# A change to a kernel

A Trainium2 kernel in raw Bass. Each change is traced through the code before it is run; then its result is given, and at the end why.

## The inputs

From the reference program:

~~~python
D_MODEL = 1024
BATCH = 1
SEQ = 1024
DEPTH = 1
DEC_BATCH = 1
DEC_SEQ = 32
PAST_LEN = 128
CHUNK = 64
HEAD_DIM = 64
CONV_DIM = 256
CONV_K = 3
FOX_HEADS = 8
FOX_DIM = FOX_HEADS * HEAD_DIM
MEM_HEADS = 4
MEM_DIM = MEM_HEADS * HEAD_DIM
N_MEM = 256
MIX_DIM = CONV_DIM + FOX_DIM + MEM_DIM
IN_COLS = 3 * CONV_DIM + 3 * FOX_DIM + FOX_HEADS + MEM_DIM
D_FF = 2816
Q_BLOCK = 128
EPS = 1e-6
F32 = jnp.float32
kernel_name = 'hybrid_streaming_conv_fox_memory_step'
_drawn_inputs = setup_inputs
def setup_inputs(seed: int = 0) -> dict:
    key = jax.random.key(seed)
    ks = jax.random.split(key, 32)
    def nrm(k, shape, scale=1.0):
        return jax.random.normal(k, shape, F32) * scale
    def gain(k, n):
        return 1.0 + 0.02 * jax.random.normal(k, (DEPTH, n), F32)
    return {
        'x_prompt': nrm(ks[0], (BATCH, SEQ, D_MODEL)),
        'x_sample': nrm(ks[1], (DEC_BATCH, DEC_SEQ, D_MODEL)),
        'cache_fox_k': nrm(ks[2], (DEPTH, DEC_BATCH, PAST_LEN, FOX_HEADS, HEAD_DIM)),
        'cache_fox_v': nrm(ks[3], (DEPTH, DEC_BATCH, PAST_LEN, FOX_HEADS, HEAD_DIM)),
        'cache_fox_logf': jax.nn.log_sigmoid(2.0 + nrm(ks[4], (DEPTH, DEC_BATCH, PAST_LEN, FOX_HEADS), 0.5)),
        'state_conv': nrm(ks[5], (DEPTH, DEC_BATCH, CONV_K - 1, CONV_DIM)),
        'cache_mem_k': nrm(ks[6], (DEPTH, DEC_BATCH, N_MEM, MEM_HEADS, HEAD_DIM)),
        'cache_mem_v': nrm(ks[7], (DEPTH, DEC_BATCH, N_MEM, MEM_HEADS, HEAD_DIM)),
        'mem_prompt': nrm(ks[8], (BATCH, N_MEM, D_MODEL)),
        'norm_ffn1': gain(ks[9], D_MODEL),
        'w_ffn1_gate': nrm(ks[10], (DEPTH, D_MODEL, D_FF), D_MODEL ** -0.5),
        'w_ffn1_up': nrm(ks[11], (DEPTH, D_MODEL, D_FF), D_MODEL ** -0.5),
        'w_ffn1_down': nrm(ks[12], (DEPTH, D_FF, D_MODEL), D_FF ** -0.5),
        'norm_mix': gain(ks[13], D_MODEL),
        'w_in': nrm(ks[14], (DEPTH, D_MODEL, IN_COLS), D_MODEL ** -0.5),
        'b_forget': 2.0 + nrm(ks[15], (DEPTH, FOX_HEADS), 0.5),
        'conv_w': nrm(ks[16], (DEPTH, CONV_K, CONV_DIM), CONV_K ** -0.5),
        'conv_b': nrm(ks[17], (DEPTH, CONV_DIM), 0.02),
        'q_norm_fox': gain(ks[18], HEAD_DIM),
        'k_norm_fox': gain(ks[19], HEAD_DIM),
        'q_norm_mem': gain(ks[20], HEAD_DIM),
        'k_norm_mem': gain(ks[21], HEAD_DIM),
        'norm_mem': gain(ks[22], D_MODEL),
        'w_mem_kv': nrm(ks[23], (DEPTH, D_MODEL, 2 * MEM_DIM), D_MODEL ** -0.5),
        'w_out': nrm(ks[24], (DEPTH, MIX_DIM, D_MODEL), MIX_DIM ** -0.5),
        'norm_ffn2': gain(ks[25], D_MODEL),
        'w_ffn2_gate': nrm(ks[26], (DEPTH, D_MODEL, D_FF), D_MODEL ** -0.5),
        'w_ffn2_up': nrm(ks[27], (DEPTH, D_MODEL, D_FF), D_MODEL ** -0.5),
        'w_ffn2_down': nrm(ks[28], (DEPTH, D_FF, D_MODEL), D_FF ** -0.5),
        'norm_final': gain(ks[29], D_MODEL),
    }
def setup_inputs(seed=0):
    import zlib
    import numpy as np
    out = dict(_drawn_inputs(seed))
    spreads = {}
    factors = {'cache_fox_logf': 33.176,
     'norm_ffn1': 4.687,
     'conv_b': 34.477,
     'q_norm_fox': 48.733,
     'k_norm_fox': 7.917,
     'q_norm_mem': 8.0,
     'k_norm_mem': 11.071,
     'norm_mem': 2.786,
     'norm_ffn2': 7.963,
     'norm_final': 8.569,
     'state_conv': 3.53}
    for name, (base, spread) in spreads.items():
        noise = np.random.default_rng([zlib.crc32(name.encode()), seed]).standard_normal(out[name].shape)
        drawn = base * np.exp(spread * noise) if base else spread * noise
        out[name] = __import__('jax').numpy.asarray(drawn.astype(out[name].dtype))
    for name, factor in factors.items():
        out[name] = (out[name] * factor).astype(out[name].dtype)
    return out
~~~

## The kernel

This version passes the check below. Parts that the changes do not touch are left out, as marked.

~~~python
import concourse.bass as bass
import concourse.mybir as mybir
from concourse.alu_op_type import AluOpType as ALU
from contextlib import ExitStack, nullcontext
F32 = mybir.dt.float32
F32R = mybir.dt.float32r
BF16 = mybir.dt.bfloat16
ACT = mybir.ActivationFunctionType
AX = mybir.AxisListType
P = 128
EPS = 1e-6
MASKED = -1e30
EXP_LN_SET = "natural_log_exp_and_others"
SILU_SET = "silu_and_others"
def hybrid_step(nc, i, o):
# ... lines 16 to 23 left out
    FH = i["b_forget"].shape[1]
    FOX = FH * HD
    MEM = i["w_mem_kv"].shape[2] // 2
    T = SEQ + DEC
    KT = D // P
    PAIR = P // HD
    CHUNKS = [(0, 384), (384, 384), (768, T - 768)]
# ... lines 31 to 33 left out
    PT = SEQ // P
    NF = DFF // (2 * P)
    HALF, QC = T // 2, T // 4
# ... lines 37 to 44 left out
    with ctx:
        def sb(name, shape, dt=F32, scope=ctx):
            return scope.enter_context(nc.sbuf_tensor(name, shape, dt))
        def sem(name):
            return ctx.enter_context(nc.semaphore(name))
        PS = ctx.enter_context(nc.psum_tensor("banks", [P, 8 * 512], F32))
        def bank(b, n, rows=P):
            return PS[0:rows, 512 * b:512 * b + n]
# ... lines 53 to 59 left out
        whi = sb("w_hi", [P, 4, KT * P], F32R)
        wlo = sb("w_lo", [P, 4, KT * P], F32R)
        ident = sb("ident", [P, P])
        onesD = sb("ones_over_d", [P, P])
# ... lines 64 to 75 left out
        g1 = ExitStack()
        HH1 = sb("hforms1_hi", [P, 7, 4, QC], F32R, g1)
        HL1 = sb("hforms1_lo", [P, 7, 4, QC], F32R, g1)
        HH0 = sb("hforms0_hi", [P, 7, 4, QC], F32R, g1)
        HL0 = sb("hforms0_lo", [P, 7, 4, QC], F32R, g1)
        HH, HL = (HH0, HH1), (HL0, HL1)
        FT = sb("hforms_f32", [P, 2, 8, QC], F32, g1)
        nr = sb("ffn_rstd", [P, T], F32, g1)
        xst = sb("x_again", [P, 2, HALF], F32, g1)
# ... lines 85 to 90 stand in the diff
        cw = sb("m1_m5", [P, QC], F32, g1)
        cu2 = sb("m1_m6", [P, QC], F32, g1)
        g1.close()
        ax = ExitStack()
        KS1 = sb("k_hi_twice", [P, PAIR, KEYS], F32R, ax)
        KS2 = sb("k_lo_and_one", [P, PAIR, KEYS], F32R, ax)
        VO = sb("v_and_ones", [P, NT + 1, PAIR, P], F32, ax)
        ktok = sb("k_by_token", [P, NT, P], F32, ax)
        ax.close()
        xT = sb("xT", [P, KT, T])
# ... lines 101 to 104 left out
        sq2 = sb("ffn_squares", [P, 2, KT, QC], F32, g2)
        sb("rest_of_forms1", [P, 14 * 4 * QC - KT * T - 2 * KT * QC], F32, g2)
        g3 = ExitStack()
        xtoka = sb("x_by_token_a", [P, 5, D], F32, g3)
        g3.close()
        aca = sb("acts_a", [P, 7, 2, 2, HALF], F32R, g2)
        astg = sb("acts_f32", [P, 4, 2, HALF], F32, g2)
        acb = sb("acts_b", [P, 4, 2, 2, HALF], F32R, g2)
        g2.close()
        ms_ = ExitStack()
# ... lines 115 to 120 stand in the diff
        sb("beside_norm", [P, T], F32, n1s)
        nsq = sb("norm_squares", [P, KT, CN], F32, n1s)
        nsum = sb("norm_sum", [P, CN], F32, n1s)
# ... lines 124 to 126 left out
        n1s.close()
# ... lines 128 to 153 left out
        fs.close()
        PRT = sb("probsT", [P, 4, 512], F32, xs)
        junk = sb("scores_minusF", [P, SEQ], F32, xs)
        nF = sb("minusF", [P, PAIR, KEYS], F32, xs)
# ... lines 158 to 163 stand in the diff
        memh = sb("memT_hi", [P, KT, NMEM], F32R, ems)
        meml = sb("memT_lo", [P, KT, NMEM], F32R, ems)
        ems.close()
        mst = sb("mix_again", [P, 3, T], F32, es)
        es.close()
        memf = [b[:, 0:4 * NMEM].rearrange("p (k n) -> p k n", k=4) for b in (mixf, vT)]
        memtok = [raw[:, 3, :], memtok1[:, :]]
        ms_.close()
# ... lines 172 to 183 left out
        FFN = semaphores("ffn", "gate_loaded up_loaded gate_sums up_sums gate_hi up_hi gate_lo up_lo gate_sums_lo "
# ... lines 185 to 187 left out
        FNORM = semaphores("ffn_norm", "squares sums mean rough dve")
        NORM = {1: semaphores("norm", "squares sums mean taken rough dve hi lo")}
        fg = semaphores("forget", "wloaded wsplit proj dve act past turned copied stored")
        W = semaphores("w_mixer", "loaded hi lo")
        CONVS = semaphores("conv", "proj stored state_loaded act dve")
        A = semaphores("att", "ck_loaded cv_loaded minusF_loaded proj squares sums rough nrm vcopied cturned past khi kdve "
                       "qhi qlo tturned tcopied scores smax mturned mcopied keyed expd pv rough_sum mixed stored")
        s_init = sem("attention_constants")
        MIX = semaphores("mix", "stored loaded0 loaded1 loaded2 hi lo")
        OUT = semaphores("w_out", "loaded0 loaded1 loaded2 loaded3 hi lo done resid")
# ... lines 198 to 203 left out
        ATTEND = MIXER[ITER["conv"]:]
        NG = len(ATTEND)
# ... lines 206 to 213 left out
        def split3(eng, out, w_hi, w_lo, x_hi, x_lo, first, last, added=False):
            eng.matmul(out, w_hi, x_hi, start=first, stop=False, skip_group_check=added)
            eng.matmul(out, w_hi, x_lo, start=False, stop=False, skip_group_check=added)
            return eng.matmul(out, w_lo, x_hi, start=False, stop=last, skip_group_check=added)
# ... lines 218 to 220 left out
        PBANK = {"fox": [0, 1, 2, 3, 4, 5, 0, 1, 7], "mem": [0, 1, 2, 3, 4]}
        NORMED = {k: [n for n, u in enumerate(PROJ[k]) if u[0] != "v"] for k in PROJ}
        SUMS_IN = {"fox": {n: n - 1 for n in range(1, 7)}, "mem": {n: n - 1 for n in range(1, 5)}}
# ... lines 224 to 257 left out
        def key_blocks(kind):
            r = []
            for j in range(PAIR):
                for e, c in FULL[kind]:
                    lo = max(P * e, 512 * c) if kind == "fox" else 512 * c
# ... lines 263 to 274 left out
        BLOCKS = {k: key_blocks(k) for k in ("fox", "mem")}
# ... lines 276 to 279 left out
        SBANK = [2, 3, 6]
# ... lines 281 to 304 left out
        MBANK = 0
        DVE_SUMS = [(0, 1), (0, 1), (1,)]
        def sums_before(n, c):
# ... lines 308 to 313 stand in the diff
        XG = [(0, 1, 2), (3, 4), (5, 6, 7, 8)]
        XBANK = [0, 2, 0, 2, 0, 2, 0, 2, 0]
        LEAD = 8
# ... lines 317 to 319 left out
        NU, NS = NF + LEAD, 2 * NF
        FORMS_AT = [4 * kk + 2 for kk in range(4)]
# ... lines 322 to 348 left out
        DBANK = [6, 7, 0, 1, 2, 3, 4, 5]
        FRUNS = [(0,), (1, 2), (3, 4), (5, 6), (7,), (8,)]
        FBANK = [6, 0, 2, 4]
        FRUN = {t: r for r, ts in enumerate(FRUNS) for t in ts}
        def f_acts(r):
            return sum(2 * len(ts) + 2 for ts in FRUNS[:r])
        def f_dves(r):
            return sum(4 + 2 * len(ts) for ts in FRUNS[:r])
# ... lines 357 to 362 stand in the diff
            return aca[:, z_p] if z_p < 7 else acb[:, z_p - 7]
        @block.sync
        def _(sp):
            def load_x(c):
                for t in XG[c]:
                    s, n = TILES[t]
                    src = xp[s:s + n, :] if t < PT else xsm[:, :]
                    sp.dma_start(x_tokens(t, n), src).then_inc(x0[f"loaded{c}"], 16)
# ... lines 371 to 480 left out
            def load_mixer(v):
                kind, it = MIXER[v]
                src = {"conv": [(w_in, U0), (w_in, C0), (w_in, B0)], "fox": [(w_in, Q0), (w_in, K0), (w_in, V0)],
# ... lines 484 to 625 left out
        def _(pool):
# ... lines 627 to 642 left out
            def ffn(n):
                f = FFN
                for g, (z, dh) in enumerate(GROUPS):
                    for p in range(NF):
                        e = 4 * NF * n + NF * g + p
                        pool.wait_ge(f["wd_hi"], e + 1)
                        pool.tensor_tensor(wlo[:, e % 4, :], raw[:, e % 4, :], whi[:, e % 4, :].bitcast(F32), ALU.subtract)\
                            .then_inc(f["wd_lo"], 1)
# ... lines 651 to 694 left out
            for v in range(ITER["conv"] + 1, len(MIXER)):
                if v == len(MIXER) - ITER["mem"] + 1:
                    for h in range(2):
                        pool.wait_ge(mp["hi"], h + 1)
                        ks = slice(4 * h, 4 * h + 4)
# ... lines 700 to 709 left out
        def _(act):
# ... lines 711 to 728 left out
            def rough(sem_, at, ms, r0):
                act.activation(r0, ms, ACT.Ln, bias=epsc[0:ms.shape[0], 0:1]).then_inc(sem_, 1)
                act.wait_ge(sem_, at + 1)
                act.activation(r0, r0, ACT.Exp, scale=-0.5).then_inc(sem_, 1)
            def first_rough(n):
                N, w = NORM[n], CHUNKS[0][1]
                act.wait_ge(N["mean"], 1)
                act.activation(nsum[:, 0:w], bank(DBANK[0], w), ACT.Copy).then_inc(N["taken"], 1)
                act.wait_ge(N["taken"], 1)
                rough(N["rough"], 0, nsum[:, 0:w], nr0[:, 0:w])
            def norm_rough(n, c):
                N, w = NORM[n], CHUNKS[c][1]
                act.wait_ge(N["mean"], c + 1)
                act.wait_ge(N["dve"], 11 * c)
                rough(N["rough"], 2 * c, bank(MBANK + c, w), nr0[:, 0:w])
            def norm_hi(n, c, ks):
                N = NORM[n]
                s, w = CHUNKS[c]
                for k in ks:
                    act.wait_ge(N["dve"], 11 * c + 3 + k + 1)
                    act.activation(hh[:, k, s:s + w], hf[:, k % 4, 0:w], ACT.Copy).then_inc(N["hi"], 1)
# ... lines 750 to 759 left out
            def part_hi(which, u, part):
                f = FFN
                G, before = (GSLOT, 0) if which == "gate" else (USLOT, 4)
                r = raw[:, :, :].rearrange("p a (h n) -> p (a h) n", n=4 * P)
# ... lines 764 to 770 stand in the diff
                    src = r[:, at:at + 1, :]
                if part < 2 and u % NU:
                    act.wait_ge(f[f"{which}_done"], 7 * LAST[u - 1] + q + n)
                elif part >= 2 and which == "gate" and u % NU:
                    act.wait_ge(f["up_done"], 7 * LAST[u - 1] + q + n)
                elif part >= 2 and which == "up":
                    act.wait_ge(f["gate_done"], 7 * LAST[u] + q + n)
                act.activation(slots(whi, wxh, G[q], n), src, ACT.Copy).then_inc(f[f"{which}_hi"], 1)
            def first_copy(which, s, b0):
# ... lines 780 to 784 left out
                act.activation(ca[:, :], bank(b0, QC), ACT.Copy).then_inc(f[f"{which}_m1"], 1)
            def silu_11(s, b0):
# ... lines 787 to 790 left out
                act.activation(gq[:, s % 2, 0, :], bank(b0, QC), ACT.Silu).then_inc(f["silu"], 1)
# ... lines 792 to 796 left out
            def forms_hi(n, z, kk):
                f = FFN
                m = 8 * n + 4 * z + kk
                act.wait_ge(f["forms"], 6 * m + 6)
# ... lines 801 to 817 stand in the diff
                act.wait_ge(f[f"act_loaded{m % 4}"], 16 * (m // 4) + 16)
                if z:
                    act.wait_ge(f["down_done"], 4 * NF * n + NF + p + 1)
                elif p == 0:
                    act.wait_ge(f["up_done"], 7 * (NS * n + NS - LEAD))
                elif p == 7:
                    act.wait_ge(f["stored"], 16 * (NS * n + NS))
                act.activation(acts(p)[:, 0, :, :], astg[:, m % 4, :, :], ACT.Copy).then_inc(f["act_hi"], 1)
            def wd_hi(n, g, p):
# ... lines 827 to 835 left out
                act.activation(whi[:, e % 4, :], raw[:, e % 4, :], ACT.Copy).then_inc(f["wd_hi"], 1)
            def ffn(n, ready, weights_free, more_free):
# ... lines 838 to 856 stand in the diff
                more_free()
                part_hi("gate", u0, 4)
                half_rough(n, 2)
                half_rough(n, 3)
                nc.scalar.preload_act_table_set(SILU_SET)
                gate_before = None
                for w, (which, u, s, z, b0, first, last) in enumerate(PRODUCTS[n]):
# ... lines 864 to 943 left out
            def mix_hi(b):
                if b < KT - 1:
                    act.wait_ge(MIX[f"loaded{b % 3}"], 16 * (b // 3) + 16)
                    src = mst[:, b % 3, :]
                else:
                    act.wait_ge(A["mixed"], 18 * NG)
                    src = mixf[:, :]
                act.activation(hh[:, b, :], src, ACT.Copy).then_inc(MIX["hi"], 1)
            def attend(g):
# ... lines 953 to 979 left out
                def tokens(q):
# ... lines 981 to 983 left out
                    src = PS[0:n, 512 * b + at:512 * b + at + nt * P].rearrange("p (t n) -> p t n", t=nt)
# ... lines 985 to 987 left out
                    for j in range(PAIR):
                        mm = act.activation(VO[0:n, t0:t0 + nt, j, half_rows(j)], src[:, :, half_rows(j)], ACT.Copy)
# ... lines 990 to 1002 left out
                def exps(n):
# ... lines 1004 to 1008 left out
                    src = bank(SBANK[n % 3], w, kr)
# ... lines 1010 to 1072 left out
                done = 0
# ... lines 1074 to 1092 left out
            for g in range(NG):
                if ATTEND[g] == ("mem", 0):
                    act.wait_ge(mp["loaded"], 32)
                    for t in range(2):
                        if t:
                            act.wait_ge(mp["act"], t)
                        act.activation(memsq[:, :], memtok[t], ACT.Square, accum_out=tiny[:, t:t + 1]).then_inc(mp["act"], 1)
                    act.wait_ge(mp["dve"], 1)
                    rough(mp["act"], 2, tiny[:, 2:4], tiny[:, 14:16])
                attend(g)
# ... lines 1103 to 1109 stand in the diff
                    n = TILES[t][1]
                    act.wait_ge(fin["turned"], 2 * t + 2)
                    if r > 1 and x == 0:
# ... lines 1113 to 1122 left out
        def _(dve):
# ... lines 1124 to 1129 left out
            def rstd(sem_, at, ms, r0, r):
                dve.scalar_tensor_tensor(r, ms, EPS, r0, ALU.add, ALU.mult).then_inc(sem_, 1)
                dve.wait_ge(sem_, at + 1)
                dve.scalar_tensor_tensor(r, r, -0.5, r0, ALU.mult, ALU.mult).then_inc(sem_, 1)
                dve.wait_ge(sem_, at + 2)
                dve.scalar_tensor_tensor(r, r, 1.5, r0, ALU.add, ALU.mult).then_inc(sem_, 1)
                dve.wait_ge(sem_, at + 3)
            def chunk_sums(n, c):
# ... lines 1138 to 1144 left out
                dve.wait_ge(N["sums"], 3 * c + 2)
                if c:
                    dve.wait_ge(N["mean"], c)
                    dve.wait_ge(N["dve"], 3)
                dve.tensor_tensor(nsum[:, 0:w], nsq[:, 0, 0:w], nsq[:, 1, 0:w], ALU.add).then_inc(N["sums"], 1)
            def norm_rstd(n, c):
                N, w = NORM[n], CHUNKS[c][1]
                dve.wait_ge(N["rough"], 2 * c + 2)
# ... lines 1153 to 1156 left out
            def norm_chunk(n, c):
# ... lines 1158 to 1161 left out
                def lo(k):
                    dve.wait_ge(N["hi"], KT * c + k + 1)
                    dve.tensor_tensor(hl[:, k, s:s + w], hf[:, k % 4, 0:w], hh[:, k, s:s + w].bitcast(F32),
                                      ALU.subtract).then_inc(N["lo"], 1)
                for k in range(KT):
                    if KT * c + k >= 4:
                        dve.wait_ge(N["lo"], KT * c + k - 3)
                    dve.scalar_tensor_tensor(hf[:, k % 4, 0:w], xT[:, k, s:s + w], gain[:, n, k:k + 1],
                                             nrm[:, 0:w], ALU.mult, ALU.mult).then_inc(N["dve"], 1)
                    if k >= 2:
                        lo(k - 2)
# ... lines 1173 to 1179 stand in the diff
                S = f[f"{which}_sums"]
                other, j = ("up", u - 1) if which == "gate" else ("gate", u)
                if part == 0:
# ... lines 1183 to 1186 left out
                    dve.tensor_tensor(SS[:, 1, :], A21, A22, ALU.add).then_inc(S, 1)
                    dve.tensor_tensor(SS[:, 2, :], A11, A21, ALU.subtract).then_inc(S, 1)
                else:
                    dve.wait_ge(S, 4 * u + 1)
                    dve.tensor_tensor(SS[:, 0, :], SS[:, 1, :], A11, ALU.subtract).then_inc(S, 1)
# ... lines 1192 to 1198 stand in the diff
                at = quad + (0 if which == "gate" else 4)
                dve.wait_ge(f[f"{which}_hi"], 5 * u + (1, 3, 5)[part])
# ... lines 1201 to 1207 stand in the diff
                dve.tensor_tensor(slots(wlo, wxl, slot, 2), SS[:, 2 * part:2 * part + 2, :],
                                  slots(whi, wxh, slot, 2).bitcast(F32), ALU.subtract)\
                   .then_inc(f[f"{which}_sums_lo"], 1)
            def combine(which, s, b0, step):
                f = FFN
                C, D = f[f"{which}_c"], f[f"{which}_done"]
                X, Y, Z = (bank(b0 + b, QC) for b in range(3))
                out = gq[:, s % 2] if which == "gate" else actf
                if step == 0:
                    dve.wait_ge(f[f"{which}_m1"], s + 1)
                    dve.wait_ge(D, 7 * s + 2)
                    dve.tensor_tensor(cu2[:, :], ca[:, :], Y, ALU.add).then_inc(C, 1)
                elif step == 1:
                    dve.wait_ge(D, 7 * s + 3)
                    dve.tensor_tensor(cw[:, :], ca[:, :], Z, ALU.add).then_inc(C, 1)
                elif step == 2:
# ... lines 1224 to 1229 left out
                    dve.tensor_tensor(out[:, 3, :], cw[:, :], Y, ALU.add).then_inc(C, 1)
                elif step == 3:
                    dve.wait_ge(D, 7 * s + 6)
                    dve.wait_ge(C, 5 * s + 1)
                    dve.tensor_tensor(out[:, 1, :], cu2[:, :], Z, ALU.add).then_inc(C, 1)
                else:
                    dve.wait_ge(D, 7 * s + 7)
                    dve.tensor_tensor(out[:, 2, :], ca[:, :], Y, ALU.add).then_inc(C, 1)
            def multiply(s, b0, q):
                f = FFN
                if q == 0:
# ... lines 1241 to 1244 left out
                    dve.tensor_tensor(actf[:, 0, :], gq[:, s % 2, 0, :], bank(b0, QC), ALU.mult).then_inc(f["prod"], 1)
                    return
                dve.wait_ge(f["silu"], 4 * s + 4)
                dve.wait_ge(f["up_c"], 5 * s + {3: 3, 1: 4, 2: 5}[q])
# ... lines 1249 to 1256 stand in the diff
                dve.tensor_tensor(q[:, 0:2, :], q[:, 0:2, :], q[:, 2:4, :], ALU.add).then_inc(N["sums"], 1)
                dve.wait_ge(N["sums"], at + 2)
                dve.tensor_tensor(q[:, 4, :], q[:, 0, :], q[:, 1, :], ALU.add).then_inc(N["sums"], 1)
            def half_rstd(n, c):
                N = FNORM
                s = QC * c
# ... lines 1263 to 1269 stand in the diff
                s = HALF * z
                q = FT[:, m % 2]
                if a == 0:
# ... lines 1273 to 1275 left out
                    dve.wait_ge(FNORM["dve"], 12 * n + 6 * z + 6)
                    if z:
                        dve.wait_ge(f["again"], 16 * (4 * n + kk + 1))
                first, last = ((0, 7), (3, 5))[a]
                k = kk + 4 * a
# ... lines 1281 to 1287 stand in the diff
                F, at = FFN["forms"], 6 * m
                q = FT[:, m % 2]
                if part == 0:
# ... lines 1291 to 1298 left out
            def forms(n, z, kk):
                forms_normed(n, z, kk, 0)
                forms_normed(n, z, kk, 1)
                forms_sums(n, z, kk, 0)
                forms_sums(n, z, kk, 1)
            def forms_lo(n, z, kk, qs=(0, 7)):
                f = FFN
                m = 8 * n + 4 * z + kk
                dve.wait_ge(f["forms_hi"], m + 1)
                r = slice(*qs)
# ... lines 1309 to 1316 stand in the diff
                forms_lo(n, 0, 1)
                forms(n, 0, 3)
# ... lines 1319 to 1326 left out
            def add_down(n, g):
# ... lines 1328 to 1331 left out
                for e in range(8):
                    d, c = 4 * dh + e // 2, e % 2
                    s = HALF * z + QC * c
# ... lines 1335 to 1338 left out
                    dve.scalar_tensor_tensor(xT[:, d, s:s + QC], bank(DBANK[e], QC), 0.5, xT[:, d, s:s + QC],
                                             ALU.mult, ALU.add).then_inc(f["resid"], 1)
# ... lines 1341 to 1355 stand in the diff
                    if first:
                        part_lo(which, u, 1)
                        sums_lo(which, u, 1)
                        part_lo(which, u, 2)
                    combine(which, s, b0, 0)
                    combine(which, s, b0, 1)
                    if nxt and first:
                        sums(*nxt, 0)
# ... lines 1364 to 1482 left out
            def mix_lo(b):
                src = mst[:, b % 3, :] if b < KT - 1 else mixf[:, :]
                dve.wait_ge(MIX["hi"], b + 1)
                dve.tensor_tensor(hl[:, b, :], src, hh[:, b, :].bitcast(F32), ALU.subtract).then_inc(MIX["lo"], 1)
            def attend(g):
# ... lines 1488 to 1538 left out
                def mixed(x):
# ... lines 1540 to 1544 left out
                    dve.tensor_tensor(lt[l, 0:w], PS[l, b:b + w], lr[l, 0:w], ALU.mult).then_inc(A["mixed"], 1)
# ... lines 1546 to 1555 left out
                for m in range(NSQ[kind]):
# ... lines 1557 to 1560 left out
                    if kind == "mem" and it == 0 and m == 0:
                        dve.wait_ge(MIX["stored"], 16 * (ITER["conv"] + g))
# ... lines 1563 to 1579 left out
            for g in range(NG):
                if ATTEND[g] == ("mem", 0):
# ... lines 1582 to 1584 left out
                    rstd(mp["dve"], 1, tiny[:, 2:4], tiny[:, 14:16], tiny[:, 12:14])
                    for t in range(2):
                        dve.tensor_scalar(memtok[t], memtok[t], tiny[:, 12 + t:13 + t], None, ALU.mult)\
                           .then_inc(mp["scaled"], 1)
                attend(g)
# ... lines 1590 to 1601 stand in the diff
                at = f_dves(r)
                k = len(tiles)
                dve.wait_ge(fin["act"], f_acts(r) + 2 * k)
                if r:
                    dve.wait_ge(fin["dve"], at)
                dve.tensor_tensor(f_cols(r, 4), f_cols(r, 0), f_cols(r, 2), ALU.add).then_inc(fin["dve"], 1)
# ... lines 1608 to 1619 left out
        def _(pe):
            pe.wait_ge(s_const, 12)
            def x_turn(t):
# ... lines 1623 to 1628 left out
                for k in range(KT):
                    b = 512 * (XBANK[t] + k // 4) + P * (k % 4)
                    mm = pe.transpose(PS[:, b:b + n], x_tokens(t, n)[:, k * P:(k + 1) * P], ident[0:n, 0:n])
                    if k % 4 == 3:
                        mm.then_inc(x0["turned"], 1)
            def norm_mean(n, c):
                w = CHUNKS[c][1]
                if c not in DVE_SUMS[n]:
                    pe.wait_ge(NORM[n]["squares"], c + 1)
                    for k in range(KT):
                        mm = pe.matmul(bank(MBANK + c, w), onesD[:, :], nsq[:, k, 0:w], start=k == 0,
                                       stop=k == KT - 1)
                    mm.then_inc(NORM[n]["mean"], 1)
                    return
                pe.wait_ge(NORM[n]["sums"], sums_before(n, c) + 3)
                pe.matmul(bank(MBANK + c, w), onesD[:, :], nsum[:, 0:w], start=True, stop=True).then_inc(NORM[n]["mean"], 1)
            def product(b, block, x_hi, x_lo, s, w, fresh=None, steps=range(KT), between=lambda: None):
                for k in steps:
                    if k == SUMS_AT:
                        between()
                    if fresh:
                        n, c = fresh
                        pe.wait_ge(NORM[n]["lo"], KT * c + k + 1)
                    ks = slice(k * P, (k + 1) * P)
                    mm = split3(pe, bank(b, w), whi[:, block, ks], wlo[:, block, ks], x_hi[:, k, s:s + w],
                                x_lo[:, k, s:s + w], k == 0, k == KT - 1)
# ... lines 1655 to 1669 stand in the diff
                old = earlier(which, s)
                def ready(q):
                    if q in (0, 3, 6):
                        pe.wait_ge(f[f"{which}_lo"], 3 * u + 1 + q // 3)
                    elif q in (1, 4):
                        pe.wait_ge(f[f"{which}_sums_lo"], 2 * u + 1 + q // 4)
                    if old and q == 0:
                        pe.wait_ge(f["silu" if old[0] == "gate" else "prod"], 4 * old[2] + 1)
# ... lines 1678 to 1683 left out
                def part(q, kk):
                    w_hi, w_lo = slots(whi, wxh, G[q], 1), slots(wlo, wxl, G[q], 1)
                    pe.wait_ge(f["forms_lo"], 8 * n + 4 * z + kk + 1)
                    ks = slice(kk * P, (kk + 1) * P)
                    mm = split3(pe, bank(b0 + CHAIN[q], QC), w_hi[:, 0, ks], w_lo[:, 0, ks], HH[z][:, q, kk, :],
                                HL[z][:, q, kk, :], q < 3 and kk == 0, kk == 3, q >= 3)
                    if kk == 3:
                        mm.then_inc(D, 1)
# ... lines 1692 to 1703 left out
            def down_group(n, g):
# ... lines 1705 to 1713 left out
                for p in range(NF):
# ... lines 1715 to 1719 left out
                    for j in range(2):
                        first, last = p == 0 and j == 0, p == NF - 1 and j == 1
                        for x in (1, 2, 3, 4, 5, 6, 7, 0) if first and mean_first else range(8):
# ... lines 1723 to 1736 left out
                            mm = split3(pe, bank(DBANK[x], QC), whi[:, e % 4, ws], wlo[:, e % 4, ws],
# ... lines 1738 to 1741 left out
            def ffn(n):
                for w, (which, u, s, z, b0, first, last) in enumerate(PRODUCTS[n]):
                    pair_product(n, which, u, s, z, b0, w == 0)
                for g in range(4):
                    down_group(n, g)
# ... lines 1747 to 1755 left out
            def forget_gates():
                pe.wait_ge(fg["wsplit"], 6)
                for c, (s, w) in enumerate(CHUNKS):
                    consumed(ITER["conv"] - 1, c + 1)
                    for k in range(KT):
                        mm = split3(pe, bank(5 + c, w), wfh[:, k, :], wfl[:, k, :], hh[:, k, s:s + w],
# ... lines 1762 to 1792 left out
            def turn_memory():
                pe.wait_ge(mp["scaled"], 2)
                for k in range(KT):
                    for t in range(2):
                        b = 512 * TOK_BANK[k // 2] + NMEM * (k % 2) + t * P
                        mm = pe.transpose(PS[:, b:b + P], memtok[t][:, k * P:(k + 1) * P], ident[:, :])
                    if k % 2:
                        mm.then_inc(mp["turned"], 1)
            def attend(g):
# ... lines 1802 to 1858 left out
                def scores(n):
# ... lines 1860 to 1875 left out
                    for c in range(0, w, 512):
# ... lines 1877 to 1880 left out
                        if diag:
                            mm = pe.matmul(PS[0:rows, base + w - rows:base + w], identb[0:rows, 0:rows],
# ... lines 1883 to 1892 left out
                def turn_four(j, h):
# ... lines 1894 to 1905 left out
                    for t in range(4):
                        mm = turn_max(2 + PT * j + 4 * h + t, (2, 3, 7, 7)[2 * j + h], t * P)
                    mm.then_inc(A["mturned"], 1)
                def keyed(n):
                    j, kc, kr, vo, q0, w, ob, oc, first, last, diag = BLOCKS[kind][n]
# ... lines 1911 to 1920 left out
                    mm = pe.matmul(dst, KS2[:, j, kc:kc + kr], Q2[:, j, q0:q0 + w], start=False, stop=not diag)
                    if diag:
                        mm = pe.matmul(PS[0:kr, at:at + kr], maskb[0:kr, 0:kr], identb[0:kr, 0:kr], start=False, stop=True)
# ... lines 1924 to 1926 left out
                def last_v(steps):
                    s, w = span(kind, 8)
                    for k in steps:
                        if k == 0:
                            pe.wait_ge(A["smax"], 18 * g + 9)
                        mm = product(PBANK[kind][8], w_slot(v, 2), hh, hl, s, w, None, (k,))
                        if k == KT - 1:
                            mm.then_inc(A["proj"], 1)
                def weigh(n):
                    j, kc, kr, vo, q0, w, ob, oc, first, last, diag = BLOCKS[kind][n]
# ... lines 1937 to 1947 left out
                for n, (what, b, c) in enumerate(PROJ[kind]):
# ... lines 1949 to 1958 left out
                    sums = (lambda m=SUMS_IN[kind][n]: head_sums(m)) if n in SUMS_IN[kind] else (lambda: None)
# ... lines 1960 to 1998 left out
                for n in range(NB[kind] + 2):
# ... lines 2000 to 2011 left out
                    for h in range(2):
                        if n == TURN2[kind][h]:
# ... lines 2014 to 2038 stand in the diff
                pe.wait_ge(FFN["resid"], 58 + 2 * t if t < 4 else 64)
                if t >= 4:
                    pe.wait_ge(fin["dve"], f_dves(FRUN[t - 4]) + 4 + 2 * (t - 4 - FRUNS[FRUN[t - 4]][0]) + 2)
                for k in range(KT):
                    b = 512 * (FBANK[t % 4] + k // 4) + P * (k % 4)
                    mm = pe.transpose(PS[0:n, b:b + P], xT[:, k, s:s + n], ident[:, :])
                    if k % 4 == 3:
                        mm.then_inc(fin["turned"], 1)
# ... lines 2047 to 2072 left out
~~~

## The check

Each version is built for the chip and then run in the instruction-level simulator with its race detector on. The run must end, and the outputs must be finite and agree with the reference within bounds. A version can fail by a data race, a semaphore race, a deadlock, NaN or inf, wrong values, a read of memory that it has not written, or a refusal by the build. The simulator fills memory that was never written with NaN and refuses most reads of bytes that still belong to an earlier tile. The race detector takes semaphore waits and drains, with what follows from them, as order. Queue order serves between TensorE's matmuls and transposes, except in the row-tile case below; on another engine it does not order a compute instruction's write after an earlier compute instruction's read, whatever the distance. It also counts as data races, when nothing orders them, two engines on one PSUM bank and 32-partition quadrant, reads included; two matmuls from different row tiles of one tiling mode into one bank and quadrant; and two Pool instructions in which different Q7 cores both read or both write the same 16 partitions, the cores being counted from each operand's start partition. A wait on an engine's compute instruction covers its earlier compute instructions. Most reads of SBUF or PSUM bytes last written under another tensor's name are refused, padding included.

## Change 1, to the kernel above

~~~diff
--- before.py
+++ after.py
@@ -85,6 +85,11 @@
         SS = sb("w_sums", [P, 4, 4 * P], F32, g1)
         wxh = sb("w_more_hi", [P, 2, 4 * P], F32R, g1)
         wxl = sb("w_more_lo", [P, 2, 4 * P], F32R, g1)
+        ge = ExitStack()
+        sb("beside_first_sums", [P, 64], F32, ge)
+        SSE = sb("first_w_sums", [P, 4, 4 * P], F32, ge)
+        nre = sb("first_rstd", [P, HALF], F32, ge)
+        ge.close()
         gq = sb("silu_gate", [P, 2, 4, QC], F32, g1)
         actf = sb("act_f32", [P, 4, QC], F32, g1)
         ca = sb("m1", [P, QC], F32, g1)
@@ -115,6 +120,9 @@
         hh = sb("h_hi", [P, KT, T], F32R, ms_)
         hl = sb("h_lo", [P, KT, T], F32R, ms_)
         mixf = sb("mix_f32", [P, T], F32, ms_)
+        sqs = ExitStack()
+        sqe = sb("first_squares", [P, 2, KT, QC], F32, sqs)
+        sqs.close()
         vT = sb("vT", [P, T], F32, ms_)
         qT = sb("qT", [P, T], F32, ms_)
         n1s = ExitStack()
@@ -158,6 +166,7 @@
         xs.close()
         es = ExitStack()
         sb("beside_sums", [P, 2 * 512 + HD + 20], F32, es)
+        sb("beside_forms", [P, 140], F32, es)
         woh = sb("w_out_hi", [P, 4, D], F32R, es)
         wol = sb("w_out_lo", [P, 4, D], F32R, es)
         ems = ExitStack()
@@ -308,6 +317,8 @@
             return 3 * sum(x < c for x in DVE_SUMS[n])
         TOK_BANK = [3, 4, 5, 7]
         OBANK = [0, 1, 2, 3, 4, 5, 6, 7]
+        def out_bank(c, d):
+            return OBANK[d % 4 if c == 2 else d]
         GSLOT = [0, 1, 2, 3, 4, 5, 6]
         USLOT = [7, 8, 9, 3, 4, 5, 6]
         CHAIN = [0, 1, 2, 0, 1, 2, 1]
@@ -357,6 +368,12 @@
         def f_cols(r, first):
             c = 8 * (r % 2) + first
             return tiny[:, c:c + len(FRUNS[r])]
+        def squares_of(n, c):
+            return (sqe if n else FT)[:, c] if c < 2 else sq2[:, c - 2]
+        def rstd_of(n, s, w):
+            return nre[:, s:s + w] if n and s + w <= HALF else nr[:, s:s + w]
+        def sums_of(u):
+            return SSE if u == NU else SS
         def x_tokens(t, n):
             return xtoka[0:n, t, :] if t < 5 else xtokb[0:n, t - 5, :]
         def acts(z_p):
@@ -764,7 +781,7 @@
                 q, n = ((0, 1), (1, 2), (3, 1), (4, 2), (6, 1))[part]
                 if part in (1, 3):
                     act.wait_ge(f[f"{which}_sums"], 4 * u + (3 if part == 1 else 4))
-                    src = SS[:, 0:2, :] if part == 1 else SS[:, 2:4, :]
+                    src = sums_of(u)[:, 0:2, :] if part == 1 else sums_of(u)[:, 2:4, :]
                 else:
                     act.wait_ge(f[f"{which}_loaded"], 32 * u + 32)
                     at = before + {0: 0, 2: 1, 4: 3}[part]
@@ -801,17 +818,17 @@
                 if z:
                     act.wait_ge(f["spilled0"], 16 * n + 16)
                     act.wait_ge(f["spilled1"], 16 * n + 16)
+                elif n and kk == 0:
+                    act.wait_ge(OUT["done"], 3 * KT)
                 act.activation(HH[z][:, :, kk, :], FT[:, m % 2, 0:7, :], ACT.Copy).then_inc(f["forms_hi"], 1)
-            def squares_of(c):
-                return FT[:, c] if c < 2 else sq2[:, c - 2]
             def half_squares(n, c, ready):
                 ready(c)
                 s = QC * c
-                act.activation(squares_of(c), xT[:, :, s:s + QC], ACT.Square).then_inc(FNORM["squares"], 1)
+                act.activation(squares_of(n, c), xT[:, :, s:s + QC], ACT.Square).then_inc(FNORM["squares"], 1)
             def half_rough(n, c):
                 N = FNORM
                 act.wait_ge(N["mean"], 4 * n + c + 1)
-                rough(N["rough"], 8 * n + 2 * c, bank(4 + c, QC), squares_of(c)[:, 5, :])
+                rough(N["rough"], 8 * n + 2 * c, bank(4 + c, QC), squares_of(n, c)[:, 5, :])
             def act_hi(n, z, p):
                 f = FFN
                 m = 2 * NF * n + NF * z + p
@@ -838,19 +855,27 @@
                 f, u0 = FFN, NU * n
                 half_squares(n, 0, ready)
                 half_squares(n, 1, ready)
+                if n:
+                    half_rough(n, 0)
+                    half_rough(n, 1)
                 weights_free()
                 part_hi("gate", u0, 0)
                 part_hi("gate", u0, 1)
-                half_rough(n, 0)
-                half_rough(n, 1)
-                part_hi("gate", u0, 2)
-                part_hi("gate", u0, 3)
+                if n == 0:
+                    half_rough(n, 0)
+                    half_rough(n, 1)
+                    part_hi("gate", u0, 2)
+                    part_hi("gate", u0, 3)
                 if n == 0:
                     for t in XG[2]:
                         x_copy(t)
                 forms_hi(n, 0, 0)
+                if n:
+                    part_hi("gate", u0, 2)
                 half_squares(n, 2, ready)
                 forms_hi(n, 0, 1)
+                if n:
+                    part_hi("gate", u0, 3)
                 half_squares(n, 3, ready)
                 forms_hi(n, 0, 2)
                 forms_hi(n, 0, 3)
@@ -1103,7 +1128,8 @@
             for b in range(4, KT):
                 mix_hi(b)
                 w_out_hi(b)
-            ffn(1, lambda c: act.wait_ge(OUT["resid"], 24), lambda: None, lambda: None)
+            ffn(1, lambda c: act.wait_ge(OUT["resid"], 2 * KT if c < 2 else 3 * KT),
+                lambda: act.wait_ge(OUT["done"], 2 * KT + 5), lambda: None)
             nc.scalar.preload_act_table_set(EXP_LN_SET)
             for r, tiles in enumerate(FRUNS):
                 for x, t in enumerate(tiles):
@@ -1173,7 +1199,7 @@
                 lo(KT - 2)
                 lo(KT - 1)
             def sums(which, u, part):
-                f = FFN
+                f, SS = FFN, sums_of(u)
                 r = raw[:, :, :].rearrange("p a (h n) -> p (a h) n", n=4 * P)
                 at = 0 if which == "gate" else 4
                 A11, A12, A21, A22 = (r[:, at + q, :] for q in range(4))
@@ -1192,7 +1218,7 @@
                     dve.wait_ge(S, 4 * u + 3)
                     dve.tensor_tensor(SS[:, 3, :], A12, SS[:, 0, :], ALU.subtract).then_inc(S, 1)
             def part_lo(which, u, part):
-                f = FFN
+                f, SS = FFN, sums_of(u)
                 quad, q = ((0, 0), (1, 3), (3, 6))[part]
                 slot = (GSLOT if which == "gate" else USLOT)[q]
                 r = raw[:, :, :].rearrange("p a (h n) -> p (a h) n", n=4 * P)
@@ -1201,7 +1227,7 @@
                 dve.tensor_tensor(slots(wlo, wxl, slot, 1), r[:, at:at + 1, :],
                                    slots(whi, wxh, slot, 1).bitcast(F32), ALU.subtract).then_inc(f[f"{which}_lo"], 1)
             def sums_lo(which, u, part):
-                f = FFN
+                f, SS = FFN, sums_of(u)
                 slot = (GSLOT if which == "gate" else USLOT)[1 + 3 * part]
                 dve.wait_ge(f[f"{which}_hi"], 5 * u + 2 + 2 * part)
                 dve.wait_ge(f[f"{which}_sums"], 4 * u + 4)
@@ -1249,8 +1275,8 @@
                 dve.tensor_tensor(actf[:, q, :], actf[:, q, :], gq[:, s % 2, q, :], ALU.mult).then_inc(f["prod"], 1)
             def half_sums(n, c):
                 N = FNORM
-                q = FT[:, c]
-                at = 3 * (n + c)
+                q = squares_of(n, c)
+                at = 3 * (2 * n + c)
                 dve.wait_ge(N["squares"], 4 * n + c + 1)
                 dve.tensor_tensor(q[:, 0:4, :], q[:, 0:4, :], q[:, 4:8, :], ALU.add).then_inc(N["sums"], 1)
                 dve.wait_ge(N["sums"], at + 1)
@@ -1263,7 +1289,7 @@
                 dve.wait_ge(N["rough"], 8 * n + 2 * c + 2)
                 if c:
                     dve.wait_ge(N["dve"], 12 * n + 3 * c)
-                rstd(N["dve"], 12 * n + 3 * c, bank(4 + c, QC), (FT[:, c] if c < 2 else sq2[:, c - 2])[:, 5, :], nr[:, s:s + QC])
+                rstd(N["dve"], 12 * n + 3 * c, bank(4 + c, QC), squares_of(n, c)[:, 5, :], rstd_of(n, s, QC))
             def forms_normed(n, z, kk, a):
                 f = FFN
                 m = 8 * n + 4 * z + kk
@@ -1281,7 +1307,7 @@
                 x = xst[:, a, :] if z else xT[:, k, 0:HALF]
                 dve.scalar_tensor_tensor(q[:, first:last + 1:last - first, :], x.rearrange("p (h n) -> p h n", h=2),
                                          gain[:, 2 * n, k:k + 1],
-                                         nr[:, s:s + HALF].rearrange("p (h n) -> p h n", h=2),
+                                         rstd_of(n, s, HALF).rearrange("p (h n) -> p h n", h=2),
                                          ALU.mult, ALU.mult).then_inc(f["forms"], 1)
             def forms_sums(n, z, kk, part):
                 m = 8 * n + 4 * z + kk
@@ -1309,8 +1335,16 @@
                 lo = dve.tensor_tensor(HL[z][:, r, kk, :], FT[:, m % 2, r, :], HH[z][:, r, kk, :].bitcast(F32), ALU.subtract)
                 if qs[1] == 7:
                     lo.then_inc(f["forms_lo"], 1)
+            def out_resid(m0, m1):
+                for m in range(m0, m1):
+                    c, d = divmod(m, KT)
+                    s, w = CHUNKS[c]
+                    dve.wait_ge(OUT["done"], m + 1)
+                    dve.tensor_tensor(xT[:, d, s:s + w], xT[:, d, s:s + w], bank(out_bank(c, d), w), ALU.add)\
+                       .then_inc(OUT["resid"], 1)
             def four_forms(n):
-                forms(n, 0, 0)
+                if n == 0:
+                    forms(n, 0, 0)
                 forms(n, 0, 1)
                 forms_lo(n, 0, 0)
                 forms(n, 0, 2)
@@ -1341,15 +1375,26 @@
             def ffn(n, ready):
                 f, u0 = FFN, NU * n
                 ready()
+                if n:
+                    half_sums(n, 0)
+                    half_sums(n, 1)
                 sums("gate", u0, 0)
                 sums("gate", u0, 1)
                 if n == 0:
-                    half_sums(0, 0)
-                half_sums(n, 1)
-                part_lo("gate", u0, 0)
-                sums_lo("gate", u0, 0)
+                    half_sums(n, 0)
+                    half_sums(n, 1)
+                    part_lo("gate", u0, 0)
+                    sums_lo("gate", u0, 0)
+                else:
+                    out_resid(2 * KT, 2 * KT + 4)
                 half_rstd(n, 0)
                 half_rstd(n, 1)
+                if n:
+                    forms(n, 0, 0)
+                    out_resid(2 * KT + 4, 2 * KT + 5)
+                    part_lo("gate", u0, 0)
+                    sums_lo("gate", u0, 0)
+                    out_resid(2 * KT + 5, 3 * KT)
                 four_forms(n)
                 for w, (which, u, s, z, b0, first, last) in enumerate(PRODUCTS[n]):
                     nxt = next_run(which, u)
@@ -1590,12 +1635,7 @@
             for b in range(4, KT):
                 mix_lo(b)
             dve.wait_ge(s_xback, 16)
-            for m in range(3 * KT):
-                c, d = divmod(m, KT)
-                s, w = CHUNKS[c]
-                dve.wait_ge(OUT["done"], m + 1)
-                dve.tensor_tensor(xT[:, d, s:s + w], xT[:, d, s:s + w], bank(OBANK[d], w), ALU.add)\
-                   .then_inc(OUT["resid"], 1)
+            out_resid(0, 2 * KT)
             ffn(1, lambda: None)
             dve.wait_ge(fin["gain"], 16)
             for r, tiles in enumerate(FRUNS):
@@ -1655,15 +1695,16 @@
                 return mm
             def half_mean(n, c):
                 N = FNORM
-                q = FT[:, c] if c < 2 else sq2[:, c - 2]
+                q = squares_of(n, c)
                 pe.wait_ge(N["squares"], 4 * n + c + 1)
                 for k in range(KT):
                     mm = pe.matmul(bank(4 + c, QC), onesD[:, :], q[:, k, :], start=k == 0, stop=k == KT - 1)
                 mm.then_inc(N["mean"], 1)
             def half_mean_of_sum(n, c):
                 N = FNORM
-                pe.wait_ge(N["sums"], 3 * (n + c) + 3)
-                pe.matmul(bank(4 + c, QC), onesD[:, :], FT[:, c, 4, :], start=True, stop=True).then_inc(N["mean"], 1)
+                pe.wait_ge(N["sums"], 3 * (2 * n + c) + 3)
+                pe.matmul(bank(4 + c, QC), onesD[:, :], squares_of(n, c)[:, 4, :], start=True, stop=True)\
+                  .then_inc(N["mean"], 1)
             def pair_product(n, which, u, s, z, b0, by_block):
                 f = FFN
                 G, D, C = GSLOT if which == "gate" else USLOT, f[f"{which}_done"], f[f"{which}_c"]
@@ -2014,25 +2055,36 @@
                             turn_four(1, h)
             for g in range(NG):
                 attend(g)
-            for c, (s, w) in enumerate(CHUNKS):
+            def out_product(c, d, ks):
+                s, w = CHUNKS[c]
+                if ks[0] == 0 and c == 1:
+                    pe.wait_ge(OUT["resid"], d + 1)
+                elif ks[0] == 0 and c == 2:
+                    pe.wait_ge(OUT["resid"], KT * (1 + d // 4) + d % 4 + 1)
+                elif ks[0] == 0 and OBANK[d] not in SBANK:
+                    pe.wait_ge(A["mixed"], 18 * (NG - 1) + {0: 12, 1: 6, 4: 15, 5: 18, 7: 9}[OBANK[d]])
+                for k in ks:
+                    if c == 0:
+                        pe.wait_ge(OUT["lo"], k + 1)
+                        pe.wait_ge(MIX["lo"], k + 1)
+                    h, l = (whi, wlo) if k < 4 else (woh, wol)
+                    ds = slice(d * P, (d + 1) * P)
+                    mm = split3(pe, bank(out_bank(c, d), w), h[:, k % 4, ds], l[:, k % 4, ds], hh[:, k, s:s + w],
+                                hl[:, k, s:s + w], k == 0, k == KT - 1)
+                if ks[-1] == KT - 1:
+                    mm.then_inc(OUT["done"], 1)
+            for c in range(2):
                 for ks in ((0, 1, 2, 3), (4, 5, 6), (7,)):
                     for d in range(KT):
-                        if ks[0] == 0 and c:
-                            pe.wait_ge(OUT["resid"], KT * (c - 1) + d + 1)
-                        elif ks[0] == 0 and OBANK[d] not in SBANK:
-                            pe.wait_ge(A["mixed"], 18 * (NG - 1) + {0: 12, 1: 6, 4: 15, 5: 18, 7: 9}[OBANK[d]])
-                        for k in ks:
-                            if c == 0:
-                                pe.wait_ge(OUT["lo"], k + 1)
-                                pe.wait_ge(MIX["lo"], k + 1)
-                            h, l = (whi, wlo) if k < 4 else (woh, wol)
-                            ds = slice(d * P, (d + 1) * P)
-                            mm = split3(pe, bank(OBANK[d], w), h[:, k % 4, ds], l[:, k % 4, ds], hh[:, k, s:s + w],
-                                        hl[:, k, s:s + w], k == 0, k == KT - 1)
-                        if ks[0] == 7:
-                            mm.then_inc(OUT["done"], 1)
-            half_mean(1, 0)
-            half_mean_of_sum(1, 1)
+                        out_product(c, d, ks)
+            for first in (0, 4):
+                for ks in ((0, 1, 2, 3), (4, 5, 6, 7)):
+                    for d in range(first, first + 4):
+                        out_product(2, d, ks)
+                if first == 0:
+                    for c in range(2):
+                        half_mean_of_sum(1, c)
+            pe.wait_ge(OUT["resid"], 3 * KT)
             ffn(1)
             for t in range(NT):
                 s, n = TILES[t]
~~~

### Trace

1. Hunks in order.
 - Adds `SSE`, `nre` and a 64-column pad over the bytes that `gq` and `actf` then take.
 - Adds `sqe` over the bytes from `vT` on, and a 140-column pad before `woh`.
 - Adds `out_bank`: chunk 2 uses banks 0-3 only.
 - Adds `squares_of`, `rstd_of`, `sums_of`.
 - ACT: `part_hi` reads `sums_of(u)`; `forms_hi` waits for `OUT["done"]` 24; `ffn(1)` is reordered, with waits `resid` 16/24 and `done` 21.
 - DVE: `sums`, `part_lo`, `sums_lo` take `sums_of(u)`; the `FNORM["sums"]` base becomes 3*(2n+c); `out_resid` is split around the start of `ffn(1)`.
 - PE: `out_product`, chunk 2 in two groups of four; two `half_mean_of_sum(1, c)` between them.

2. Sizes. T = 1056, HALF = 528, QC = 264, chunks (0,384), (384,384), (768,288), KT = 8, NF = 2816/256 = 11, NU = 19, NS = 22.

3. `FNORM["sums"]`. n = 0 gives bases 0 and 3, n = 1 gives 6 and 9, and each `half_sums` increments three times. PE waits for 9 and 12 in `half_mean_of_sum(1, c)`. The counts agree.

4. Banks 4 and 5 for the means. Do they still hold unread chunk 1 products? DVE issues `out_resid(0, 2 * KT)` before `half_sums(1, 0)`, and PE waits for `sums` 9, so all 16 residual reads are covered. The chunk 2 products stay in banks 0-3.

5. Chunk 2 waits. d = 0..3 wait for `resid` 9..12, the chunk 1 reads of banks 0-3. d = 4..7 wait for 8*2+d%4+1 = 17..20, the reads m = 16..19 of the same banks. Both sets are right.

6. Is there a cycle? `half_sums(1, c)` needs the ACT squares, which need `resid` 16, which needs done 16. PE has issued that before the means. `out_resid(16, 20)` needs done 20, reached after d = 3 of chunk 2. ACT's `done` 21 is m = 20, which needs `resid` 20. DVE then runs `half_rstd` (ACT issued `half_rough` before `weights_free`), `forms(1, 0, 0)`, m = 20, then `part_lo`. No cycle shows in these lines.

7. Weights. `part_hi("gate", 19, 0)` writes `whi` after done 21. The k < 4 products of d = 4..7 all precede the first ks = (4,5,6,7) product on PE, so `whi` has no reader left. `woh` and `wol` may lie under `HH0`; ACT waits for done 24 at kk = 0 before writing it. `forms(1, 0, 0)` writes `FT[:, 0]` earlier, and whether the 140-column pad keeps the `es` buffers off `FT` depends on lines left out. What lies under the second half of `sqe` is also left out.

8. Layout of the early buffers, relative to the start of `gq`. Pad: bytes 0-256. `SSE`: 256-8448, four rows of 2048, so rows 0 and 1 are 256-2304 and 2304-4352. `nre`: 8448-10560. `gq` is 2*4*264*4 = 8448 bytes, so `gq[:, 0]` is 0-4224 with quarter 0 at 0-1056 and quarter 3 at 3168-4224. `actf` is 8448-12672. So `SSE` lies over `gq`, and `nre` over the first half of `actf`.

9. `nre`. It is read by `forms_normed` for z = 0. `actf` is written by the up products' `combine`, after `up_done`; PE reaches that only after waits on `forms_lo`, which follow those reads on DVE. That is closed.

10. `SSE` for the gate. Its rows are copied by `part_hi("gate", 19, 1)` and `(…, 3)` and read by `sums_lo`. The gate product waits for `gate_sums_lo` at q = 1 and q = 4. The write of `gq` by `combine` step 2 follows a later product. Rows 0 and 1 are thereby finished before a gate result lands.

11. Who else gets `SSE`? `sums_of(u)` tests only `u == NU`; it does not test `which`. The up weights have the same index: for up, `other, j = ("gate", u)`, and `part_hi` waits on `f[f"{which}_sums"]` at 4u for both. So `sums("up", 19, …)`, `part_hi("up", 19, 1)` and `(…, 3)`, `sums_lo("up", 19, …)` and `part_lo` use `SSE` too.

12. When does that happen? The DVE loop in `ffn` runs `combine(which, s, b0, 0)`, `combine(…, 1)`, then `if nxt and first: sums(*nxt, 0)`. `next_run` is left out, but the `other` rule makes up 19 the run after gate 19. So `SSE` rows 1 and 2 (2304-6400) are written after gate product s = 22 has passed `gate_done` 7*22+3.

13. What does gate s = 22 write? s % 2 = 0, so `gq[:, 0]`. `silu_11` writes `gq[:, s % 2, 0, :]`, bytes 0-1056, on ACT. `combine` steps 2, 3, 4 write quarters 3, 1, 2, bytes 1056-4224, on DVE. These values must live until `multiply` with the up product. `SSE` row 0 (256-2304) for up is written by `SS[0] = SS[1] - A11`, overlapping quarters 0, 1 and part of 2; row 1 overlaps quarters 2 and 3.

14. Is there an order? The printed part of `combine` waits on `gate_done` and `gate_c`, which count the gate product. Lines of `silu_11` and `combine` step 2 are left out, but in the code before, up's sums lived in `SS`, apart from `gq`, and the diff adds no wait to either. `part_hi` with part 1 and u = 19 has u % NU = 0, so it takes no product wait; it waits only for `up_sums` 4*19+3. ACT's silu write of bytes 256-1056 and DVE's write of row 0 concern different semaphores. ACT's read of rows 0-1 and DVE's writes of quarters 3 and 1 are likewise unpaired. The Trainium skill's big-picture page says engines run in parallel and unsynchronised access to one memory is a hazard.

15. Could a lucky order save it? All row 0-1 accesses would have to end, by a wait, before the first `gq[:, 0]` write. Row 0 is only begun after `gate_done` 7s+3, right when quarter 0 becomes ready, and no changed line ties the two. Depending on the left-out interleaving, a read of `SSE` bytes last written as `gq` could also be refused, and the values would be wrong.

16. Forecast. The semaphore counts, banks and PE order appear to hold. The fault is that `sums_of` hands `SSE` to the up weights of u = 19 as well, while gate s = 22 is filling `gq[:, 0]` over them. The unordered ACT and DVE accesses should be met first as a data race; the refused stale-name read is the next candidate.

Verdict before the run: it fails with a data race (chance of passing: 17 in 100).

### Result

The version failed with a data race.

~~~text
RaceCondition: Single-core race (core 0)
WRITE(silu_gate) without proper synchronization with prior op WRITE(first_w_sums) which is DVE instruction #1511, but this WRITE is only synchronized with DVE instructions through #1504.
Prior Instruction I-8436 : DVE TensorTensor wait:S[ffn_up_sums]>=77 out=[dt.float32@first_w_sums_set:[[2048, 128], [1, 512]]] in=[dt.float32@first_w_sums_set+512:[[2048, 128], [1, 512]], dt.float32@w_raw_set+2048:[[4096, 128], [1, 512]]] op=AluOpType.subtract  update:S[ffn_up_sums]++1
Current Instruction I-3868 : ACT Activation wait:S[ffn_prod]>=84 out=[dt.float32@silu_gate_set:[[2112, 128], [1, 264]]] in=[dt.float32@banks_set:[[4096, 128], [1, 264]], 0, 1, 0] func=ActivationFunctionType.Silu  update:S[ffn_silu]++1
~~~

## Trying a fix

Steps 11 to 13 found it: the prior `first_w_sums` write waits for `ffn_up_sums` 77 = 4*19+1, so it is row 0 of the up sums; the silu write (`ffn_prod` 84) fills `gq`. `sums_of` must test `which` too, leaving up in `SS`.

~~~diff
--- before.py
+++ after.py
@@ -373,6 +373,6 @@
         def rstd_of(n, s, w):
             return nre[:, s:s + w] if n and s + w <= HALF else nr[:, s:s + w]
-        def sums_of(u):
-            return SSE if u == NU else SS
+        def sums_of(which, u):
+            return SSE if which == "gate" and u == NU else SS
         def x_tokens(t, n):
             return xtoka[0:n, t, :] if t < 5 else xtokb[0:n, t - 5, :]
@@ -782,5 +782,5 @@
                 if part in (1, 3):
                     act.wait_ge(f[f"{which}_sums"], 4 * u + (3 if part == 1 else 4))
-                    src = sums_of(u)[:, 0:2, :] if part == 1 else sums_of(u)[:, 2:4, :]
+                    src = sums_of(which, u)[:, 0:2, :] if part == 1 else sums_of(which, u)[:, 2:4, :]
                 else:
                     act.wait_ge(f[f"{which}_loaded"], 32 * u + 32)
@@ -1200,5 +1200,5 @@
                 lo(KT - 1)
             def sums(which, u, part):
-                f, SS = FFN, sums_of(u)
+                f, SS = FFN, sums_of(which, u)
                 r = raw[:, :, :].rearrange("p a (h n) -> p (a h) n", n=4 * P)
                 at = 0 if which == "gate" else 4
@@ -1219,5 +1219,5 @@
                     dve.tensor_tensor(SS[:, 3, :], A12, SS[:, 0, :], ALU.subtract).then_inc(S, 1)
             def part_lo(which, u, part):
-                f, SS = FFN, sums_of(u)
+                f = FFN
                 quad, q = ((0, 0), (1, 3), (3, 6))[part]
                 slot = (GSLOT if which == "gate" else USLOT)[q]
@@ -1228,5 +1228,5 @@
                                    slots(whi, wxh, slot, 1).bitcast(F32), ALU.subtract).then_inc(f[f"{which}_lo"], 1)
             def sums_lo(which, u, part):
-                f, SS = FFN, sums_of(u)
+                f, SS = FFN, sums_of(which, u)
                 slot = (GSLOT if which == "gate" else USLOT)[1 + 3 * part]
                 dve.wait_ge(f[f"{which}_hi"], 5 * u + 2 + 2 * part)
~~~

Up 19 now writes and reads `SS`, which `gq` does not overlay. Gate 19 keeps `SSE`; its rows 0 and 1 are finished before `gate_sums_lo` lets PE make the products that `gq[:, 0]` waits for. Up 19's first `SS` write follows a wait on `gate_done`, hence all output products. No count or space changes. The remaining risk is an overlay or wait in left-out lines that the first race hid, which seems small. Chance of passing: 88 in 100.

The patched version passed the check.

The run confirms that the race is gone and that no later fault stops the check; the patched version was not run on a chip. The patch cures the fault: up 19 returns to `SS`, no wait is added, and the change gives up only the early buffer for up. Dropping the unused binding in `part_lo` alters no instruction. The reasoning before that run rested on left-out waits of `silu_11` where it said what `gq[:, 0]` waits for.

## Why change 1 failed

The deciding rule is that, where two tensors share bytes, the last accesses of the one must be ordered before the first write of the other. Between two engines, here DVE and ACT, only a wait or a drain, with what follows from it, gives that order. Before the change, the up sums lay in `SS`, apart from `gq`, so no such wait was needed.

On a chip the fault is real: the Trainium skill's architecture overview calls unsynchronised access to one memory a hazard. Either the sums or the silu result can be lost.

The trace in hindsight. The forecast was right, by the right cause. Step 11 decided it, and step 14 named the silu write against row 0, the pair of the message.

Step 11 is false in "and `part_lo` use `SSE` too": the printed `part_lo` subtracts from `r[:, at:at + 1, :]` and only binds `SS`.

Step 12 inferred `next_run` from the `other` rule, and step 14 rested on left-out lines of `silu_11`; the message confirms up at u = 19 and the missing order. Step 7's doubts about `FT` and `sqe` are cleared for the simulator, since the patched version keeps those placements and passes. Step 15's refused stale read was not met first, and the patched version does not have it.

To carry over. When one use of a shared scratch buffer is moved to bytes that another tensor takes over later, check that the selecting condition names every index that tells the uses apart, here `which` as well as u, and trace the last user it admits against the first write of the successor.
